# A change to a kernel

A Trainium2 kernel in Tile. Each change is traced through the code before it is run; then its result is given, and at the end why.

## The inputs

From the reference program:

~~~python
D_MODEL = 1024
BATCH = 1
SEQ = 256
DEPTH = 2
N_MIXERS = 2
N_A = (DEPTH + 1) // 2
N_B = DEPTH // 2
LRU_WIDTH = D_MODEL
N_LRU_BLOCKS = 4
LRU_BLOCK = LRU_WIDTH // N_LRU_BLOCKS
CONV_WIDTH = 4
LRU_C = 8.0
A_MIN = 0.9
A_MAX = 0.999
HEAD_DIM = 64
N_HEADS = D_MODEL // HEAD_DIM
Q_BLOCK = 128
D_FF = int(math.ceil(8 * D_MODEL / 3 / 256)) * 256
RMS_EPS = 1e-6
DEPTH_2 = 1
MOBA_HEADS = 8
MOBA_HEAD_DIM = 64
MOBA_BLOCK = 256
MOBA_TOPK = 3
MOBA_Q_CHUNK = 64
DIFF_HEADS = 4
DIFF_HEAD_DIM = 64
ATTN_Q_BLOCK = 128
ROPE_THETA = 10000.0
N_GROUPS = 4
EXPERTS_PER_GROUP = 8
N_EXPERTS = N_GROUPS * EXPERTS_PER_GROUP
EXPERT_TOPK = 2
D_EXPERT = 512
NORM_EPS = 1e-6
NEG_INF = -1e30
MOBA_WIDTH = MOBA_HEADS * MOBA_HEAD_DIM
DIFF_QK_WIDTH = DIFF_HEADS * 2 * DIFF_HEAD_DIM
DIFF_V_WIDTH = DIFF_HEADS * 2 * DIFF_HEAD_DIM
_SEGMENTS = (MOBA_WIDTH, MOBA_WIDTH, MOBA_WIDTH, DIFF_QK_WIDTH, DIFF_QK_WIDTH, DIFF_V_WIDTH, D_MODEL, D_MODEL)
IN_WIDTH = sum(_SEGMENTS)
def setup_inputs(seed=0):
    out = dict(first_inputs(seed))
    for name, value in second_inputs(seed + 1).items():
        if name != "x":
            out[name + "_2"] = value
    return out
def setup_inputs(seed=0):
    import zlib
    import numpy as np
    out = dict(_drawn_inputs(seed))
    spreads = {}
    factors = {'lru_gate_b': 8.0,
     'b_ada_2': 3.224,
     'norm1_g_2': 8.0,
     'lambda_q1_2': 8.0,
     'lambda_k1_2': 8.0,
     'lambda_k2_2': 8.0,
     'diff_subln_g_2': 8.0,
     'norm2_g_2': 5.242,
     'b_group_2': 7.684,
     'b_expert_2': 8.0,
     'final_g_2': 2.949}
    for name, (base, spread) in spreads.items():
        noise = np.random.default_rng([zlib.crc32(name.encode()), seed]).standard_normal(out[name].shape)
        drawn = base * np.exp(spread * noise) if base else spread * noise
        out[name] = jnp.asarray(drawn.astype(out[name].dtype))
    for name, factor in factors.items():
        out[name] = (out[name] * factor).astype(out[name].dtype)
    return out
~~~

## The kernel

This version passes the check below. Parts that the changes do not touch are left out, as marked.

~~~python
import math
from contextlib import ExitStack
import concourse.bass as bass
import concourse.tile as tile
from concourse import mybir
from concourse.bass import ds
from concourse._compat import with_exitstack
F32 = mybir.dt.float32
F32R = mybir.dt.float32r
AF = mybir.ActivationFunctionType
ALU = mybir.AluOpType
PSUM = bass.MemoryType.PSUM
P = 128
S = 256
D = 1024
NC_D = D // P
D_FF = 2816
EPS = 1e-6
BIG = 1e30
NE = 32
CAP = 64
FCH = [(0, 512), (512, 512), (1024, 512), (1536, 512), (2048, 384), (2432, 384)]
LAM_INIT = 0.8 - 0.6 * math.exp(0.0)
IN2 = [
    ("qm", 0), ("km", 512), ("vm", 1024), ("qd", 1536), ("kd", 2048), ("vd", 2560),
    ("gm0", 3072), ("gd0", 4096), ("gm1", 3584), ("gd1", 4608),
]
RING = 16
AHEAD = 4
SPLIT_AHEAD = 4
PK = {}
_n = 0
for _name, _w in (
    ("mix0", 8), ("mix1", 8), ("ffn0", 8), ("ffn1", 8), ("b_in", 16), ("conv_w", 32),
    ("conv_b", 8), ("gate_b", 16), ("lam", 8), ("norm1", 8), ("norm2", 8), ("b_ada", 48),
    ("c", 8),
):
    PK[_name] = (_n, _w)
    _n += _w
PK_W = _n
RW = {}
_n = 0
for _name, _w in (
    ("b_out", 1024), ("final_norm", 1024), ("g1", 1024), ("g2", 1024), ("final_g", 1024),
    ("subln", 128), ("lq1", 64), ("lk1", 64), ("lq2", 64), ("lk2", 64), ("b_router", 40),
):
    RW[_name] = (_n, _w)
    _n += _w
RW_W = _n
CS = {"ident": (0, 128), "cos": (128, 128), "sin": (256, 128), "iota": (384, CAP + 1)}
CS_W = 384 + CAP + 1
CR = {n: (128 * i, 128) for i, n in enumerate(("ident", "negz", "negc", "ntri", "nones", "slow", "ones"))}
CR_W = 128 * len(CR)
class Stream:
    def __init__(self, k, units):
        self.k = k
        self.units = units
        self.raws = {}
        self.parts = {}
        self.loaded = 0
        self.done = 0
        self.pos = 0
        self.ahead = AHEAD
        self.gated = {}
    def load(self, upto):
        k = self.k
        while self.loaded < min(upto, len(self.units)):
            name, srcs, kc, cols, _ = self.units[self.loaded]
            t = k.big(F32, f"w{self.loaded}")
            v = t[:, : kc * cols].rearrange("p (k n) -> p k n", k=kc)
            for k0, k1, ap in srcs:
                k.nc.sync.dma_start(v[:, k0:k1, :], ap)
            self.raws[self.loaded] = v
            self.loaded += 1
    def pump(self, upto=None, most=2):
# ... lines 76 to 78 left out
        while self.pos < min(end, 2 * len(self.units)) and (upto is not None or n < most):
            i, half = divmod(self.pos, 2)
            self.pos += 1
            _, _, kc, cols, hl = self.units[i]
            if not hl:
                continue
            n += 1
            self.load(i + 1)
            if half == 0:
                H, L = k.big(F32R, f"w{i}H"), k.big(F32R, f"w{i}L")
                self.parts[i] = tuple(x[:, : kc * cols].rearrange("p (k n) -> p k n", k=kc) for x in (H, L))
            mid = (kc + 1) // 2
            s = slice(0, mid) if half == 0 else slice(mid, kc)
            raw, (H, L) = self.raws[i][:, s, :], (x[:, s, :] for x in self.parts[i])
            if self.units[i][0] in self.gated:
                g = self.gated[self.units[i][0]][:, None, :].to_broadcast(list(raw.shape))
                nc.gpsimd.tensor_tensor(raw, raw, g, op=ALU.mult)
            nc.scalar.copy(H, raw)
            nc.vector.tensor_tensor(L, raw, H.bitcast(F32), op=ALU.subtract)
            if half == 1:
                del self.raws[i]
    def take(self, name):
        i = self.done
        assert self.units[i][0] == name, (self.units[i][0], name)
        self.done += 1
        self.load(i + 1 + self.ahead)
        if not self.units[i][4]:
            return self.raws.pop(i)
        self.pump(2 * i + 2)
        return self.parts.pop(i)
class Side:
    def __init__(self, st):
        self.st, self.now, self.queue = st, 0, []
    def spawn(self, gen, delay=0):
        item = [self.now + delay, gen]
        self.queue.append(item)
        if delay == 0:
            self.step(item)
        return item
    def finish(self, *items):
        for item in items:
            if any(x is item for x in self.queue):
                self.queue = [x for x in self.queue if x is not item]
                for _ in item[1]:
                    pass
    def step(self, item):
        try:
            while item[0] <= self.now:
                item[0] = self.now + next(item[1])
        except StopIteration:
            self.queue = [x for x in self.queue if x is not item]
    def run(self):
        for item in list(self.queue):
            if item[0] <= self.now:
                self.step(item)
    def tick(self):
        self.now += 1
        self.run()
        self.st.pump()
    def flush(self):
        while self.queue:
            self.now = max(self.now + 1, min(x[0] for x in self.queue))
            self.run()
class Operand:
    def __init__(self, H, L, chunks):
        self.H, self.L = (x.rearrange("p (c t) -> p c t", c=chunks) for x in (H, L))
        self.parts = (self.H, self.L)
        self.late = {}
    def write_later(self, item, ts, cs):
        for t in ts:
            for c in cs:
                self.late[t, c] = item
    def need(self, side, ts, cs):
        for t in ts:
            for c in cs:
                item = self.late.pop((t, c), None)
                if item is not None:
                    side.finish(item)
class Kern:
    def __init__(self, ctx, tc, A):
        self.tc, self.nc, self.A = tc, tc.nc, A
        pool = lambda name, bufs=1, **kw: ctx.enter_context(tc.tile_pool(name=name, bufs=bufs, **kw))
        self.ringp = pool("ring", RING)
        self.one = pool("one", 1)
        self.t4p = pool("t4", 10)
        self.t2p = pool("t2", 6)
        self.smp = pool("sm", 6)
        self.psp = pool("ps", 8, space=PSUM)
        self.uid = 0
    def nm(self, s):
        self.uid += 1
        return f"{s}_{self.uid}"
    def big(self, dt, name):
        return self.ringp.tile([P, 2048], dt, tag="ring", name=self.nm(name))
    def t4(self, dt=F32, name="t4"):
        return self.t4p.tile([P, 1024], dt, tag="t4", name=self.nm(name))
    def t2(self, dt=F32, name="t2", tag="t2", bufs=None):
        w = 512 if tag == "t2" else 256
        return self.t2p.tile([P, w], dt, tag=tag, name=self.nm(name), bufs=bufs)
    def sm(self, w=1, name="sm", dt=F32, tag=None, bufs=None):
        return self.smp.tile([P, w], dt, tag=tag or f"sm{w}", name=self.nm(name), bufs=bufs)
    def ps(self, name="ps"):
        return self.psp.tile([P, 512], F32, tag="ps", name=self.nm(name))
    def mm(self, out, lhsT, rhs, start, stop, skip=False):
        self.nc.tensor.matmul(out, lhsT, rhs, start=start, stop=stop, skip_group_check=skip)
    def mm3(self, out, lH, lL, rH, rL, start, stop):
        self.mm(out, lH, rH, start, False)
        self.mm(out, lH, rL, False, False)
        self.mm(out, lL, rH, False, stop)
    def pk(self, name, i=0, n=1):
        o, _ = PK[name]
        return self.pkt[:, o + i : o + i + n]
    def row(self, name, tile_):
        o, w = RW[name]
        self.nc.sync.dma_start(tile_, self.A["rows"][:, o : o + w].partition_broadcast(P))
    def sumsq(self, src, acc, scale=1.0 / 32):
        junk = self.t2(name="junk")
        self.nc.scalar.activation(junk[:, : src.shape[-1]], src, AF.Square, scale=scale, accum_out=acc)
    def rsqrt(self, parts, eps=EPS):
        nc = self.nc
        ms, r = self.sm(name="ms"), self.sm(name="rs", tag="rs")
        if parts.shape[-1] == 2:
            nc.vector.tensor_scalar(ms, parts[:, 0:1], parts[:, 1:2], eps, op0=ALU.add, op1=ALU.add)
        else:
            nc.vector.tensor_scalar(ms, parts, eps, None, op0=ALU.add)
        nc.gpsimd.tensor_tensor(r, ms, self.mhalf, op=ALU.pow)
        return r
    def rstd(self, src):
        ss = self.sm(2, name="ss")
        for h in range(2):
            self.sumsq(src[:, 512 * h : 512 * h + 512], ss[:, h : h + 1])
        return self.rsqrt(ss)
    def new_xT(self, name):
        return Operand(self.big(F32R, name + "H"), self.big(F32R, name + "L"), NC_D)
    def to_T(self, src, t, xT, g, bias=None, halves=(0, 1)):
        nc = self.nc
        H, L = xT.parts
        for b in halves:
            p = self.ps("pT")
            for i in range(4):
                c = b * 4 + i
                nc.tensor.transpose(p[:, i * P : (i + 1) * P], src[:, c * P : (c + 1) * P], self.ident)
            for i in range(4):
                c = b * 4 + i
# ... lines 223 to 226 left out
    def tok_mm(self, out, xT, cs, t, W, first, last):
        xT.need(self.side, [t], cs)
        (xH, xL), (WH, WL) = xT.parts, W
        n = len(cs)
        for i, c in enumerate(cs):
            s = slice(t * P, (t + 1) * P)
            self.mm3(out, xH[:, c, s], xL[:, c, s], WH[:, i, :], WL[:, i, :], first and i == 0, last and i == n - 1)
def weight_units(A):
    U = []
    def add(name, ap, kc, cols, hl=True):
        U.append((name, [(0, kc, ap)], kc, cols, hl))
    def rows(w, r0, nr, c0, ncol):
        return w[r0 : r0 + nr, c0 : c0 + ncol].rearrange("(k p) n -> p k n", p=P)
    w = A["lru_w_in"][0]
    gw = A["lru_gate_w"][0]
    def gates(n):
        srcs = [(2 * g, 2 * g + 2, gw[g, n].rearrange("(k p) d -> p k d", p=P)) for g in range(2)]
        U.append((f"lg{n}", srcs, 4, 256, True))
    for n in range(4):
        add(f"lr{n}", rows(w, 0, D, D + 256 * n, 256), 8, 256)
        if n:
            gates(n - 1)
    for n in range(4):
        add(f"lu{n}", rows(w, 0, D, 256 * n, 256), 8, 256)
        if n == 0:
            gates(3)
    w = A["lru_w_out"][0]
    for kh in range(2):
        for nh in range(2):
            add(f"lo{kh}{nh}", rows(w, kh * 512, 512, nh * 512, 512), 4, 512)
    ada = A["w_ada_2"][0]
    def mod(cb):
        for kh in range(2):
            add(f"ad{cb}{kh}", rows(ada, kh * 512, 512, cb * 512, 512), 4, 512, False)
    def ffn(l):
        wi, wo = A["ffn_w_in"][l], A["ffn_w_out"][l]
        def out(j):
            f0, fw = FCH[j]
            for nh in range(2):
                add(f"fo{l}{j}{nh}", rows(wo, f0, fw, nh * 512, 512), fw // P, 512)
        for j, (f0, fw) in enumerate(FCH):
            for gu in range(2):
                for kh in range(2):
# ... lines 270 to 284 left out
        for nh in range(2):
# ... lines 286 to 292 left out
        for nh in range(2):
            add(f"p{name}{nh}", rows(A[f"w_proj_{name}_2"][0], 0, 512, nh * 512, 512), 4, 512)
    w = A["w_out_2"][0]
    for kh in range(2):
        for nh in range(2):
            add(f"bo{kh}{nh}", rows(w, kh * 512, 512, nh * 512, 512), 4, 512)
    for q in range(NE // 2):
        for name in ("gate", "up"):
            for kh in range(2):
                for j in range(2):
                    add(f"{name}{q}{kh}{j}", rows(A[f"w_{name}_2"][0, 2 * q + j], kh * 512, 512, 0, 512), 4, 512, False)
        for nh in range(2):
# ... lines 305 to 308 left out
def two_blocks_kernel(ctx, tc, A, out, stop=None):
# ... lines 310 to 314 left out
    cst = k.one.tile([P, CS_W], F32, tag="cst", name="cst")
    con = lambda name: cst[:, CS[name][0] : CS[name][0] + CS[name][1]]
    k.ident = con("ident")
    k.pkt = k.one.tile([P, PK_W], F32, tag="pk", name="pkt")
    xres = k.one.tile([P, 2, D], F32, tag="xres", name="xres")
    nc.sync.dma_start(k.pkt, A["params"])
    nc.sync.dma_start(xres[:, 0, :], A["x"][0, 0:P, :])
    nc.sync.dma_start(cst[:, 0:P], A["consts"][:, 0:P])
    nc.sync.dma_start(xres[:, 1, :], A["x"][0, P : 2 * P, :])
    k.mhalf = k.one.tile([P, 1], F32, tag="mhalf", name="mhalf")
    nc.gpsimd.memset(k.mhalf, -0.5)
    st.load(2)
    def dump():
        for t in range(2):
            nc.sync.dma_start(out[0, t * P : (t + 1) * P, :], xres[:, t, :])
    def act_set(name):
        tc.keep_in_program_order(nc.scalar.preload_act_table_set(name))
    def feat_mm(W, kc, f, mov):
        p = k.ps("pf")
        o = p[:, 0:256]
        (WH, WL), (mH, mL) = W, mov
        for i in range(kc):
            s = slice(f * P, (f + 1) * P)
            k.mm3(o, WH[:, i, s], WL[:, i, s], mH[:, i, :], mL[:, i, :], i == 0, i == kc - 1)
        return o
    def x_mm(W, f):
        xT.need(side, range(2), range(8))
        return feat_mm(W, 8, f, xT.parts)
    def tok_block(names, xT, cols, each, tfirst=False):
# ... lines 344 to 354 left out
        for kh in range(2):
            W = st.take(names[kh])
# ... lines 357 to 363 left out
    def out_proj(prefix, yT, each):
        acc = [[None, None], [None, None]]
        for nh in range(2):
            W = st.take(f"{prefix}0{nh}")
# ... lines 368 to 377 left out
    def add_res(t, nh, p):
        s = slice(nh * 512, (nh + 1) * 512)
        nc.vector.tensor_tensor(xres[:, t, s], p, xres[:, t, s], op=ALU.add)
    def residual_norm(g):
        xT, rs, ss = k.new_xT("x"), [None, None], [None, None]
        def each(t, nh, p):
            add_res(t, nh, p)
            s = slice(nh * 512, (nh + 1) * 512)
            if nh == 0:
                ss[t] = k.sm(2, "ss")
            k.sumsq(xres[:, t, s], ss[t][:, nh : nh + 1])
            if nh == 1:
                rs[t] = k.rsqrt(ss[t])
            def later():
                k.to_T(xres[:, t, :], t, xT, g, halves=(nh,))
                yield 0
            xT.write_later(spawn(later(), 1), [t], range(4 * nh, 4 * nh + 4))
        return xT, rs, each
    lam = k.pk("lam", 0, 8)
    e8, s8, q8, a8, sp2 = (k.sm(8, n, tag=f"l{n}", bufs=1) for n in ("e", "s", "q", "a", "sp2"))
    hb = k.sm(16, "hb", bufs=1)
    nc.scalar.activation(e8, lam, AF.Abs)
    nc.scalar.activation(e8, e8, AF.Exp, scale=-1.0)
# ... lines 401 to 415 left out
    for t in range(2):
        r = k.rstd(xres[:, t, :])
        xn = k.t4(name="xn")
        nc.vector.tensor_scalar(xn, xres[:, t, :], r, None, op0=ALU.mult)
        k.to_T(xn, t, xT, k.pk("mix0", 0, 8))
    st.pump(2)
    recs = {}
    Tall, hall = k.big(F32, "T"), k.big(F32, "h")
    def rec_block(n):
        W = st.take(f"lr{n}")
        rc = k.t4(name="rc")[:, : 2 * 259].rearrange("p (f t) -> p f t", f=2)
        rec = k.t2(name="rec").rearrange("p (f t) -> p f t", f=2)
        rH = k.t2(F32R, name="rH").rearrange("p (f t) -> p f t", f=2)
        rL = k.t2(F32R, name="rL").rearrange("p (f t) -> p f t", f=2)
        nc.gpsimd.memset(rc[:, :, 0:3], 0.0)
        for f in range(2):
            c = 2 * n + f
# ... lines 433 to 438 left out
            nc.scalar.copy(rH[:, f, :], rec[:, f, :])
            nc.gpsimd.tensor_tensor(rL[:, f, :], rec[:, f, :], rH[:, f, :].bitcast(F32), op=ALU.subtract)
            tick()
        recs[n] = (rec, rH, rL)
    def gate_block(n):
        WH, WL = st.take(f"lg{n}")
        rec, rH, rL = recs.pop(n)
        T, ig = (x[:, n * 512 : (n + 1) * 512] for x in (Tall, hall))
        for f in range(2):
            c = 2 * n + f
            s = slice(f * 256, (f + 1) * 256)
            for g, dst in ((0, T), (1, ig)):
                W = (WH[:, 2 * g : 2 * g + 2, :], WL[:, 2 * g : 2 * g + 2, :])
# ... lines 452 to 456 left out
    def recurrence(ns):
        sqs = []
        for n in ns:
            sqs.append(k.t2(name="sq"))
            nc.scalar.activation(sqs[-1], Tall[:, n * 512 : (n + 1) * 512], AF.Sqrt)
        act_set("gelu_apprx_tanh_and_others")
        for n, sq in zip(ns, sqs):
            T, h = (x[:, n * 512 : (n + 1) * 512] for x in (Tall, hall))
            R = k.t2(name="R")
            nc.gpsimd.tensor_tensor(h, h, sq, op=ALU.mult)
            nc.vector.tensor_scalar(R, T, 1.0, None, op0=ALU.add)
            nc.vector.reciprocal(R, R)
            nc.vector.tensor_scalar(T, R, 2.0, -1.0, op0=ALU.mult, op1=ALU.add)
            nc.gpsimd.tensor_tensor(h, h, R, op=ALU.mult)
            yield 1
            for f in range(2):
# ... lines 473 to 475 left out
    def gelu_block(n):
        W = st.take(f"lu{n}")
        for f in range(2):
            c = 2 * n + f
            o = x_mm(W, f)
            gl = k.t2(name="gl")[:, 0:256]
            nc.scalar.activation(gl, o, AF.Gelu_apprx_tanh, bias=k.pk("b_in", c))
            def product(c=c, gl=gl):
                side.finish(first if c < 6 else last)
                h = hall[:, c * 256 : (c + 1) * 256]
                nc.vector.tensor_tensor(gl, gl, h, op=ALU.mult)
                nc.scalar.copy(yT.H[:, c, :], gl)
                nc.vector.tensor_tensor(yT.L[:, c, :], gl, yT.H[:, c, :].bitcast(F32), op=ALU.subtract)
                yield 0
# ... lines 490 to 492 left out
    cr = k.one.tile([P, CR_W], F32R, tag="cr", name="cr")
    conr = lambda name: cr[:, CR[name][0] : CR[name][0] + CR[name][1]]
    for n in range(4):
        rec_block(n)
# ... lines 497 to 502 left out
    for n in range(1, 4):
        gelu_block(n)
    crf = k.t4(name="crf")[:, 0:CR_W]
    nc.sync.dma_start(crf, A["consts_r"])
    nc.scalar.copy(cr, crf)
    bo = k.t4(name="bo")
    k.row("b_out", bo)
    for t in range(2):
        nc.gpsimd.tensor_tensor(xres[:, t, :], xres[:, t, :], bo, op=ALU.add)
    xT, rs, each = residual_norm(k.pk("ffn0", 0, 8))
    out_proj("lo", yT, each)
# ... lines 514 to 516 left out
    csil = k.one.tile([P, 8], F32, tag="csil", name="csil")
# ... lines 518 to 520 left out
    modT = k.one.tile([P, 48], F32, tag="modT", name="modT")
    gates = {}
    for name, cb in (("g1", 4), ("g2", 10)):
        gates[name] = k.one.tile([P, D], F32, tag=name, name=name) if name == "g2" else k.t4(name=name)
        k.row(name, gates[name])
    def modulation(cb, raws):
        acc = k.t2(name="adacc")
        for kh in range(2):
            for i in range(4):
                c = csil[:, 4 * kh + i : 4 * kh + i + 1]
                if kh == 0 and i == 0:
                    nc.vector.tensor_scalar(acc, raws[kh][:, i, :], c, None, op0=ALU.mult)
                else:
# ... lines 534 to 552 left out
    def ffn(l, xT, rs, each):
        acc = [[None, None], [None, None]]
        nj = len(FCH)
        hT = {}
        def out_chunk(j):
            h = hT.pop(j)
            n = FCH[j][1] // P
            for nh in range(2):
                W = st.take(f"fo{l}{j}{nh}")
                for t in range(2):
                    if j == 0:
                        acc[t][nh] = k.ps("acc")
                    k.tok_mm(acc[t][nh], h, range(n), t, W, j == 0, False)
                    tick()
        def hidden_T(j, t, h):
            n = FCH[j][1] // P
            pT = k.ps("hT")
            for i in range(n):
                nc.tensor.transpose(pT[:, i * P : (i + 1) * P], h[:, i * P : (i + 1) * P], k.ident)
            pv = pT[:, : n * P].rearrange("p (c t) -> p c t", c=n)
            hv, lv = (x[:, :n, t * P : (t + 1) * P] for x in hT[j].parts)
            nc.scalar.copy(hv, pv)
            nc.vector.tensor_tensor(lv, pv, hv.bitcast(F32), op=ALU.subtract)
            yield 0
# ... lines 577 to 579 left out
            def gate(t, p):
                sg[t] = k.t2(name="sg")
                nc.scalar.activation(sg[t][:, :fw], p[:, :fw], AF.Silu, scale=rs[t])
            def up(t, p):
                h = sg[t][:, :fw]
                nc.vector.scalar_tensor_tensor(h, p[:, :fw], rs[t], h, op0=ALU.mult, op1=ALU.mult)
                hT[j].write_later(spawn(hidden_T(j, t, h), 1), [t], range(fw // P))
# ... lines 587 to 608 left out
    def token_factors():
        pr = k.ps("rbc")
        for t in range(2):
            dg = k.t2(name="dg")[:, 0:P]
            nc.vector.tensor_scalar(dg, k.ident, rs[t], None, op0=ALU.mult)
            k.mm(pr[:, t * P : (t + 1) * P], conr("nones").bitcast(F32), dg, t == 0, t == 1, True)
        nc.vector.tensor_scalar(rbc, pr[:, 0:256], -1.0, None, op0=ALU.mult)
        yield 0
    def v_block(nh):
        def each(t, p):
            nc.scalar.activation(vt[:, t, nh * 512 : (nh + 1) * 512], p, AF.Copy, scale=rs[t])
            if nh == 0 and t == 1:
                spawn(token_factors())
        tok_block([f"av{nh}{kh}" for kh in range(2)], xT, 512, each, tfirst=nh == 0)
    oT = k.new_xT("o")
# ... lines 624 to 665 left out
    def qk_group(g):
        qk2 = k.t4(name="qk").rearrange("p (i f t) -> p i f t", i=2, f=2)
        for qk in range(2):
            W = st.take(f"aq{g}{qk}")
            for f in range(2):
                o = x_mm(W, f)
                nc.vector.scalar_tensor_tensor(qk2[:, qk, f, :], o, 0.125 if qk == 0 else 1.0, rbc, op0=ALU.mult, op1=ALU.mult)
                tick()
        for f in range(2):
            oT.write_later(spawn(head_pair(2 * g + f, qk2[:, 0, f, :], qk2[:, 1, f, :]), 1 + 2 * f), range(2), [2 * g + f])
# ... lines 676 to 686 left out
    geff = [None, *(k.one.tile([P, 8], F32, tag=f"geff{i}", name=f"geff{i}") for i in (1, 2))]
# ... lines 688 to 692 left out
    def between_blocks(t, nh, p):
# ... lines 694 to 717 left out
        def later():
            for hb in range(2):
                to_T_mod(xn, t, xTb, geff[1], modT[:, 0:8], hb)
            yield 0
        xTb.write_later(spawn(later(), 2), [t], range(8))
    def to_T_mod(src, t, xT, g, b, hb):
        p = k.ps("pT")
        for i in range(4):
# ... lines 726 to 744 left out
    nlam = k.one.tile([P, 1], F32, tag="nlam", name="nlam")
    sub_g = k.one.tile([P, 128], F32, tag="subg", name="subg")
    k.row("subln", sub_g)
    def lambda_():
        lq = lqk[:, 0:256].rearrange("p (i two d) -> p i two d", i=2, two=2)
        l2 = k.sm(2, "l2")
        lprod = lqk[:, 256:384].rearrange("p (i d) -> p i d", i=2)
        nc.vector.tensor_tensor(lprod, lq[:, :, 0, :], lq[:, :, 1, :], op=ALU.mult)
        nc.vector.tensor_reduce(l2, lprod, axis=mybir.AxisListType.X, op=ALU.add)
        nc.scalar.activation(l2, l2, AF.Exp)
        nc.vector.tensor_tensor(nlam, l2[:, 1:2], l2[:, 0:1], op=ALU.subtract)
        nc.vector.tensor_scalar(nlam, nlam, -LAM_INIT, None, op0=ALU.add)
        nc.vector.tensor_scalar(sub_g, sub_g, 1.0 - LAM_INIT, None, op0=ALU.mult)
        yield 0
# ... lines 759 to 761 left out
    def rotated(name, dst, scale, tfirst=False):
        def each(t, p):
            pv = p.rearrange("p (h d) -> p h d", h=8)
            rot, swp = k.t2(name="rot"), k.t2(name="swp")
            rv, sv = (x.rearrange("p (h d) -> p h d", h=8) for x in (rot, swp))
            nc.vector.tensor_tensor(rv, pv, cos[:, t : t + 1, :].to_broadcast([P, 8, 64]), op=ALU.mult)
            for a, b in ((0, 32), (32, 0)):
                nc.vector.tensor_tensor(sv[:, :, a : a + 32], pv[:, :, b : b + 32], sin[:, t : t + 1, a : a + 32].to_broadcast([P, 8, 32]), op=ALU.mult)
            nc.gpsimd.tensor_tensor(rot, rot, swp, op=ALU.add)
            def later():
                pT = k.ps("rT")
                for i in range(4):
                    nc.tensor.transpose(pT[:, i * P : (i + 1) * P], rot[:, i * P : (i + 1) * P], k.ident)
                nc.scalar.activation(dst[:, :, t * P : (t + 1) * P], pT.rearrange("p (c t) -> p c t", c=4), AF.Copy, scale=scale)
                yield 0
            qk_late.append(spawn(later(), 2))
        tok_block([f"b{name}{kh}" for kh in range(2)], xT, 512, each, tfirst)
    def values(name, v):
        tok_block([f"b{name}{kh}" for kh in range(2)], xT, 512, lambda t, p: nc.scalar.copy(v[:, t, :], p))
    SEG = ((0, 128), (128, 384))
    def softmaxes(qT, kT, c):
# ... lines 783 to 789 left out
        for hp in range(2):
            for i, s in enumerate((slice(0, 128), slice(256, 384))):
                k.mm(zz[hp][:, s], conr("ident"), conr("negc"), False, i == 1, True)
        for hp in range(2):
            z = zz[hp]
            nm, ss = k.sm(2, "nm"), k.sm(2, "ss")
            e = k.t2(name="e")
            for i, (a, b) in enumerate(SEG):
                nc.vector.tensor_reduce(nm[:, i : i + 1], z[:, a:b], axis=mybir.AxisListType.X, op=ALU.max, negate=True)
                nc.scalar.activation(e[:, a:b], z[:, a:b], AF.Exp, bias=nm[:, i : i + 1], accum_out=ss[:, i : i + 1])
# ... lines 800 to 802 left out
    def weights_T(e):
        pT = k.ps("wT")
        for i in range(3):
            nc.tensor.transpose(pT[:, i * P : (i + 1) * P], e[:, i * P : (i + 1) * P], k.ident)
        w = k.t2(name="wT")
        nc.scalar.copy(w[:, 0:384], pT[:, 0:384])
        return w
    moT = Operand(*(k.t4(F32R, "mo" + x) for x in "HL"), 4)
    def moba_pair(c):
        got = softmaxes(qm, km, c)
        for e, rr in got:
            for i, (a, b) in enumerate(SEG):
                nc.vector.tensor_scalar(e[:, a:b], e[:, a:b], rr[:, i : i + 1], None, op0=ALU.mult)
        yield 3
# ... lines 817 to 826 left out
    def diff_head(h):
        (e1, r1), (e2, r2) = softmaxes(qd, kd, h)
        nc.vector.tensor_scalar(r2, r2, nlam, None, op0=ALU.mult)
        for i, (a, b) in enumerate(SEG):
            nc.vector.tensor_scalar(e1[:, a:b], e1[:, a:b], r1[:, i : i + 1], None, op0=ALU.mult)
            nc.vector.scalar_tensor_tensor(e1[:, a:b], e2[:, a:b], r2[:, i : i + 1], e1[:, a:b], op0=ALU.mult, op1=ALU.add)
# ... lines 833 to 835 left out
        hs_ = slice(h * P, (h + 1) * P)
        p = k.ps("od")
        k.mm(p[:, 0:P], w[:, 0:128], vd[:, 0, hs_], True, False, True)
        k.mm(p[:, P : 2 * P], w[:, 128:256], vd[:, 0, hs_], False, False, True)
        k.mm(p[:, P : 2 * P], w[:, 256:384], vd[:, 1, hs_], False, True, True)
        ss, r = k.sm(2, "ss"), k.sm(2, "r2")
        for t in range(2):
            k.sumsq(p[:, t * P : (t + 1) * P], ss[:, t : t + 1], 1.0)
        nc.vector.tensor_scalar(ss, ss, 1.0 / P, EPS, op0=ALU.mult, op1=ALU.add)
        nc.gpsimd.tensor_tensor(r, ss, k.mhalf.to_broadcast([P, 2]), op=ALU.pow)
        od = k.t2(name="od")[:, 0:256].rearrange("p (t d) -> p t d", t=2)
        for t in range(2):
            nc.vector.scalar_tensor_tensor(od[:, t, :], p[:, t * P : (t + 1) * P], r[:, t : t + 1], sub_g, op0=ALU.mult, op1=ALU.mult)
        yield 1
        pT = k.ps("onT")
        for t in range(2):
            nc.tensor.transpose(pT[:, t * P : (t + 1) * P], od[:, t, :], k.ident)
        nc.scalar.copy(doT.H[:, h, :], pT[:, 0:256])
        nc.vector.tensor_tensor(doT.L[:, h, :], pT[:, 0:256], doT.H[:, h, :].bitcast(F32), op=ALU.subtract)
    vm, vd = k.big(F32, "v").rearrange("p (i t n) -> i p t n", i=2, t=2)
    qm, km = k.big(F32, "qkm").rearrange("p (i c t) -> i p c t", i=2, c=4)
# ... lines 857 to 865 left out
    moT.need(side, range(2), range(4))
    doT = Operand(*(k.t4(F32R, "do" + x) for x in "HL"), 4)
    for h in range(4):
        doT.write_later(spawn(diff_head(h), 2 + 3 * h), range(2), [h])
    gate = {}
    for name in ("gm0", "gd0", "gm1", "gd1"):
        g = gate[name] = k.t4(name="gate").rearrange("p (t n) -> p t n", t=2)
        tok_block([f"b{name}{kh}" for kh in range(2)], xT, 512, lambda t, p: nc.scalar.activation(g[:, t, :], p, AF.Tanh, scale=0.5))
    mT = k.new_xT("m")
    for kh in range(2):
        for nh in range(2):
            st.gated[f"bo{kh}{nh}"] = gates["g1"][:, nh * 512 : (nh + 1) * 512]
    def proj(name, nh, o, each):
        W = st.take(f"p{name}{nh}")
        for t in range(2):
            p = k.ps("y")
            k.tok_mm(p, o, range(4), t, W, True, True)
            each(t, p)
            tick()
    def merged_T(nh, t, m):
        pT = k.ps("mT")
        for i in range(4):
            nc.tensor.transpose(pT[:, i * P : (i + 1) * P], m[:, i * P : (i + 1) * P], k.ident)
        pv = pT.rearrange("p (c t) -> p c t", c=4)
        hv, lv = (x[:, 4 * nh : 4 * nh + 4, t * P : (t + 1) * P] for x in mT.parts)
        nc.scalar.activation(hv, pv, AF.Copy, scale=0.5)
        nc.vector.scalar_tensor_tensor(lv, pv, 0.5, hv.bitcast(F32), op0=ALU.mult, op1=ALU.subtract)
        yield 0
    for nh in range(2):
        def moba_out(t, p):
            g = gate[f"gm{nh}"][:, t, :]
            nc.vector.scalar_tensor_tensor(g, g, 1.0, p, op0=ALU.add, op1=ALU.mult)
        proj("moba", nh, moT, moba_out)
    for nh in range(2):
        def diff_out(t, p):
            g, m = gate[f"gd{nh}"][:, t, :], gate[f"gm{nh}"][:, t, :]
            nc.vector.scalar_tensor_tensor(g, g, 1.0, p, op0=ALU.add, op1=ALU.mult)
            nc.vector.tensor_tensor(m, m, g, op=ALU.add)
            mT.write_later(spawn(merged_T(nh, t, m), 1), [t], range(4 * nh, 4 * nh + 4))
        proj("diff", nh, doT, diff_out)
    wr = k.one.tile([P, 8, 40], F32, tag="wr", name="wr")
    nc.sync.dma_start(wr, A["w_router"].rearrange("p (c n) -> p c n", c=8))
    br = k.one.tile([P, 40], F32, tag="br", name="br")
    k.row("b_router", br)
    xrH, xrL = ([k.t4(F32R, "xr" + n) for t in range(2)] for n in "HL")
    sh2 = modT[:, 24:32]
    rs2 = [None, None]
    def router_row():
        p = k.ps("shw")
        for c in range(8):
            k.mm(p[0:40, 0:1], wr[:, c, :], sh2[:, c : c + 1], c == 0, c == 7)
        col = k.sm(1, "shw")
        nc.vector.tensor_copy(col[0:40, :], p[0:40, 0:1])
        yield 1
        p = k.ps("shw")
        k.mm(p[:, 0:40], col[0:40, 0:1].to_broadcast([40, P]), k.ident[0:40, 0:40], True, True)
        nc.vector.tensor_tensor(br, br, p[:, 0:40], op=ALU.add)
    spawn(router_row(), 1)
    ss2, lT = [None, None], [None, None]
    lg = k.one.tile([P, 2, 40], F32, tag="lg", name="lg")
    routed = []
    def after_mix(t, nh, p):
# ... lines 928 to 931 left out
        if nh == 0:
            ss2[t] = k.sm(2, "ss")
        k.sumsq(xres[:, t, s], ss2[t][:, nh : nh + 1])
        if nh == 1:
            r = rs2[t] = k.rsqrt(ss2[t])
        def later():
            pT = k.ps("pT")
            for i in range(4):
                c = 4 * nh + i
                nc.tensor.transpose(pT[:, i * P : (i + 1) * P], xres[:, t, c * P : (c + 1) * P], k.ident)
            hg = k.t2(name="hg")
            for i in range(4):
                c = 4 * nh + i
                o, v = hg[:, i * P : (i + 1) * P], pT[:, i * P : (i + 1) * P]
                if i % 2:
                    nc.scalar.activation(o, v, AF.Copy, scale=geff[2][:, c : c + 1])
                else:
                    nc.vector.tensor_scalar(o, v, geff[2][:, c : c + 1], None, op0=ALU.mult)
            if nh == 1:
                nc.scalar.activation(xrH[t], xres[:, t, :], AF.Copy, scale=r)
                nc.vector.scalar_tensor_tensor(xrL[t], xres[:, t, :], r, xrH[t].bitcast(F32), op0=ALU.mult, op1=ALU.subtract)
            if nh == 0:
                lT[t] = k.ps("lT")
# ... lines 955 to 959 left out
            if nh == 0:
                return
            lS = k.t2(name="lT")
            nc.scalar.copy(lS[0:40, 0:P], lT[t][0:40, 0:P])
            if t == 0:
                yield 1
            pl = k.ps("lg")
            nc.tensor.transpose(pl[:, 0:40], lS[0:40, 0:P], k.ident[0:40, 0:40])
            nc.vector.scalar_tensor_tensor(lg[:, t, :], pl[:, 0:40], r, br, op0=ALU.mult, op1=ALU.add)
        routed.append(spawn(later(), 1))
    out_proj("bo", mT, after_mix)
    if stop == "mix2":
        side.flush()
        return dump()
    fg = k.t4(name="fg")
    k.row("final_g", fg)
    st.ahead = RING - 2
    st.load(st.done + st.ahead)
    side.finish(*routed)
    rt = k.t4(name="rt")
    off = [0]
    def cut(*shape):
        n = math.prod(shape)
        v = rt[:, off[0] : off[0] + n]
        off[0] += n
        names = "abc"[: len(shape)]
        return v.rearrange(f"p ({' '.join(names)}) -> p {' '.join(names)}", **dict(zip(names, shape))) if len(shape) > 1 else v
    iota, iota1 = con("iota")[:, 0:32], con("iota")[:, 1 : CAP + 1]
    U32 = mybir.dt.uint32
    gu, eu = (k.one.tile([P, 2, 8], U32, tag=n, name=n) for n in ("gu", "eu"))
# ... lines 990 to 1003 left out
    ar = k.one.tile([P, 2, 2, 32], F32R, tag="ar", name="ar")
# ... lines 1005 to 1007 left out
    for i in range(2):
        k.mm(p[:, 0:32], conr("slow"), ar[:, i, 0, :], i == 0, False, True)
        k.mm(p[:, 32:64], conr("slow"), ar[:, i, 1, :], False, False, True)
        k.mm(p[:, 32:64], conr("ones"), ar[:, i, 0, :], False, i == 1, True)
    arf = ar.bitcast(F32)
    both, place, wt, wto = cut(2, 32), cut(2, 32), cut(2, 32), cut(2, 32)
    nc.vector.tensor_tensor(both, arf[:, 0], arf[:, 1], op=ALU.add)
    nc.vector.scalar_tensor_tensor(place, p[:, 0:64].rearrange("p (t e) -> p t e", t=2), 1.0, both, op0=ALU.add, op1=ALU.mult)
    wtr = k.one.tile([P, 2, 2, 32], F32R, tag="wtr", name="wtr")
    n_over = k.one.tile([1, 1], mybir.dt.int32, tag="nover", name="n_over")
    def token_weights():
# ... lines 1019 to 1036 left out
        p = k.ps("over")
        k.mm(p[0:1, 0:1], over1, conr("ones")[:, 0:1].bitcast(F32), True, True)
        nc.vector.tensor_copy(n_over, p[0:1, 0:1])
    def dispatch(q):
        sel = k.t2(F32R, "sel", tag="sel", bufs=2).rearrange("p (t e c) -> p t e c", t=2, e=2)
        for t in range(2):
            nc.vector.tensor_tensor(
                sel[:, t], iota1[:, None, :].to_broadcast([P, 2, CAP]),
                place[:, t, 2 * q : 2 * q + 2, None].to_broadcast([P, 2, CAP]), op=ALU.is_equal)
        sel = sel.rearrange("p t e c -> p t (e c)")
        xs = k.t4(name="xs").rearrange("p (c s) -> p c s", c=8)
        for c4 in range(2):
            p = k.ps("xs")
            for i in range(4):
                c = 4 * c4 + i
                n = 0
                for x in (xrH, xrL):
                    for t in range(2):
                        k.mm(p[:, i * P : (i + 1) * P], x[t][:, c * P : (c + 1) * P], sel[:, t], i == 0 and n == 0, i == 3 and n == 3, True)
                        n += 1
            for i in range(4):
                c = 4 * c4 + i
                pv = p[:, i * P : (i + 1) * P]
                if i % 2:
                    nc.scalar.activation(xs[:, c, :], pv, AF.Identity, scale=geff[2][:, c : c + 1], bias=sh2[:, c : c + 1])
                else:
                    nc.vector.tensor_scalar(xs[:, c, :], pv, geff[2][:, c : c + 1], sh2[:, c : c + 1], op0=ALU.mult, op1=ALU.add)
        return xs, sel
    def places(q, sel):
        p = k.ps("sT")
        for t in range(2):
            nc.tensor.transpose(p[:, t * P : (t + 1) * P], sel[:, t].bitcast(F32), k.ident)
        n = 0
        for t in range(2):
            for h in range(2):
                k.mm(p[:, 256:258], sel[:, t], wtr[:, h, t, 2 * q : 2 * q + 2], False, n == 3, True)
                n += 1
        sT = k.t2(F32R, "sT", tag="sT", bufs=2)
        nc.vector.tensor_copy(sT[:, 0:256], p[:, 0:256])
        ws = k.sm(1, "wsl")
        for j in range(2):
            nc.vector.tensor_copy(ws[64 * j : 64 * j + 64, :], p[64 * j : 64 * j + 64, 256 + j : 257 + j])
        return sT, ws
    def experts_in(q, xs):
        hid = k.t2(name="hid")
        for name in ("gate", "up"):
            p = k.ps(name)
            for kh in range(2):
                W = [st.take(f"{name}{q}{kh}{j}") for j in range(2)]
                for i in range(4):
                    c = 4 * kh + i
                    for j in range(2):
                        k.mm(p[64 * j : 64 * j + 64, :], xs[:, c, j * CAP : (j + 1) * CAP], W[j][:, i, :], c == 0, c == 7, True)
            if name == "gate":
                nc.scalar.activation(hid, p, AF.Silu)
            else:
                nc.vector.tensor_tensor(hid, p, hid, op=ALU.mult)
        return hid
    def experts_out(q, hid, sT, ws):
        p = k.ps("hidT")
        for i in range(4):
            nc.tensor.transpose(p[:, i * P : (i + 1) * P], hid[:, i * P : (i + 1) * P], k.ident)
        hT = k.t2(name="hidT")
        nc.vector.tensor_copy(hT, p)
        for nh in range(2):
            s = slice(nh * 512, (nh + 1) * 512)
            p = k.ps("down")
            W = [st.take(f"down{q}{nh}{j}") for j in range(2)]
            for i in range(4):
                for j in range(2):
                    k.mm(p[64 * j : 64 * j + 64, :], hT[:, i * P + 64 * j : i * P + 64 * j + 64], W[j][:, i, :], i == 0, i == 3, True)
            o, oH, oL = k.t2(name="o"), k.t2(F32R, "oH"), k.t2(F32R, "oL")
            nc.vector.scalar_tensor_tensor(o, p, ws, gates["g2"][:, s], op0=ALU.mult, op1=ALU.mult)
            nc.scalar.copy(oH, o)
            nc.vector.tensor_tensor(oL, o, oH.bitcast(F32), op=ALU.subtract)
            for t in range(2):
                p = k.ps("comb")
                k.mm(p, sT[:, t * P : (t + 1) * P], oH, True, False)
                k.mm(p, sT[:, t * P : (t + 1) * P], oL, False, True)
                add_res(t, nh, p)
    def overflow():
        ctr = k.one.tile([P, 1], F32, tag="ctr", name="ctr")
        nc.vector.memset(ctr, 0.0)
        if 1:
            e=0
            h2T = [k.t4(name="h2T").rearrange("p (c t) -> p c t", c=4) for i in range(2)]
            for c in range(8):
                p = k.ps("h2T")
                for t in range(2):
                    for h, x in enumerate((xrH, xrL)):
                        k.mm(p[:, t * P : (t + 1) * P], x[t][:, c * P : (c + 1) * P], conr("ident"), t == 0 and h == 0, t == 1 and h == 1, True)
                nc.vector.tensor_scalar(h2T[c // 4][:, c % 4, :], p[:, 0:256], geff[2][:, c : c + 1], sh2[:, c : c + 1], op0=ALU.mult, op1=ALU.add)
            for z in range(2):
                t = k.t4(name="ow"); nc.vector.memset(t, 0.0)
            return
            hT = k.t4(name="ohT").rearrange("p (c t) -> p c t", c=4)
            for t in range(2):
                p = k.ps("ohT")
                for i in range(4):
                    nc.tensor.transpose(p[:, i * P : (i + 1) * P], hid[t][:, i * P : (i + 1) * P], k.ident)
                nc.vector.tensor_copy(hT[:, :, t * P : (t + 1) * P], p.rearrange("p (c t) -> p c t", c=4))
            oh, wc = k.t2(name="ooh")[:, 0:64], k.sm(2, "owc")
            ohv = oh.rearrange("p (t e) -> p t e", t=2)
            nc.vector.tensor_scalar(oh[:, 0:32], iota, ctr, None, op0=ALU.is_equal)
            nc.vector.tensor_tensor(ohv[:, 1, :], ohv[:, 0, :], wto[:, 1, :], op=ALU.mult)
            nc.vector.tensor_tensor(ohv[:, 0, :], ohv[:, 0, :], wto[:, 0, :], op=ALU.mult)
            nc.vector.tensor_reduce(wc, ohv, axis=mybir.AxisListType.X, op=ALU.add)
            p = [[k.ps("od") for nh in range(2)] for t in range(2)]
            for c in range(4):
                W = piece("w_down_2", c, 1024)
                for t in range(2):
                    for nh in range(2):
                        k.mm(p[t][nh], hT[:, c, t * P : (t + 1) * P], W[:, 0, nh * 512 : (nh + 1) * 512], c == 0, c == 3)
            for t in range(2):
                for nh in range(2):
                    s = slice(nh * 512, (nh + 1) * 512)
                    y, x = k.t2(name="oy"), xres[:, t, s]
                    nc.vector.scalar_tensor_tensor(y, p[t][nh], wc[:, t : t + 1], gates["g2"][:, s], op0=ALU.mult, op1=ALU.mult)
                    nc.vector.tensor_tensor(x, x, y, op=ALU.add)
            nc.vector.tensor_scalar(ctr, ctr, 1.0, None, op0=ALU.add)
    nq, QIF = NE // 2, 3
    xs, sel = dispatch(0)
    token_weights()
    sT, ws = places(0, sel)
    for q in range(nq):
        hid = experts_in(q, xs)
        if False:
            ET = mybir.EngineType
            rv = nc.values_load(n_over[0:1, 0:1], engines=(ET.PE, ET.DVE, ET.Activation, ET.Pool, ET.SP), min_val=0, max_val=512)
            with tc.If(rv > 0):
                overflow()
        if q + 1 < nq and q != QIF:
            xs, sel = dispatch(q + 1)
        experts_out(q, hid, sT, ws)
        if q == QIF:
            ET = mybir.EngineType
            rv = nc.values_load(n_over[0:1, 0:1], engines=(ET.PE, ET.DVE, ET.Activation, ET.Pool, ET.SP), min_val=0, max_val=512)
            with tc.If(rv > 0):
                overflow()
            xs, sel = dispatch(q + 1)
        if q + 1 < nq:
            sT, ws = places(q + 1, sel)
    for t in range(2):
        ss = k.sm(2, "ss")
        for nh in range(2):
            s = slice(nh * 512, (nh + 1) * 512)
            k.sumsq(xres[:, t, s], ss[:, nh : nh + 1])
        r = k.rsqrt(ss)
        o = k.t4(name="out")
        for nh in range(2):
            s = slice(nh * 512, (nh + 1) * 512)
            nc.vector.scalar_tensor_tensor(o[:, s], xres[:, t, s], r, fg[:, s], op0=ALU.mult, op1=ALU.mult)
            nc.sync.dma_start(out[0, t * P : (t + 1) * P, s], o[:, s])
_DIRECT = [
    "x", "lru_w_in", "lru_gate_w", "lru_w_out", "attn_w_qkv", "attn_w_o", "ffn_w_in", "ffn_w_out",
    "w_ada_2", "w_in_2", "w_proj_moba_2", "w_proj_diff_2", "w_out_2",
    "w_gate_2", "w_up_2", "w_down_2",
]
def _arrays(inputs):
    import numpy as np
    g = {n: np.asarray(v) for n, v in inputs.items()}
    got = {n: np.ascontiguousarray(g[n]) for n in _DIRECT}
    def feat(v):
        return np.reshape(v, (-1, P)).T
# ... lines 1201 to 1208 left out
    rowed = {
        "b_out": g["lru_b_out"][0], "final_norm": g["final_norm"], "g1": b[2048:3072], "g2": b[5120:6144],
        "final_g": g["final_g_2"], "subln": g["diff_subln_g_2"][0], "lq1": g["lambda_q1_2"][0],
        "lk1": g["lambda_k1_2"][0], "lq2": g["lambda_q2_2"][0], "lk2": g["lambda_k2_2"][0],
# ... lines 1213 to 1223 left out
    consts = {
        "ident": np.eye(P), "negz": np.where(i[:, None] >= i[None, :], -BIG, 0.0),
        "negc": np.where(i[None, :] > i[:, None], -BIG, 0.0), "ntri": np.where(i[:, None] >= i[None, :], -1.0, 0.0),
        "nones": -np.ones((P, P)), "slow": np.where(i[:, None] < i[None, :], 1.0, 0.0),
        "cos": two(cos, cos), "sin": two(-sin, sin), "iota": np.tile(np.arange(CAP + 1), (P, 1)), "ones": np.ones((P, P)),
# ... lines 1229 to 1232 left out
def kernel(**inputs):
    import concourse.bacc as _bacc
    import concourse.tile as _tile
    from concourse.bass_utils import run_bass_kernel_spmd as _run
    nc = _bacc.Bacc("TRN2", target_bir_lowering=False, num_devices=1)
    arrays, A = {}, {}
    for name, a in _arrays(inputs).items():
        arrays[f"in_{name}_dram"] = a
        A[name] = nc.dram_tensor(f"in_{name}_dram", a.shape, mybir.dt.from_np(a.dtype), kind="ExternalInput").ap()
    out = nc.dram_tensor("out_0_dram", (1, S, D), F32, kind="ExternalOutput").ap()
    with _tile.TileContext(nc) as tc:
        two_blocks_kernel(tc, A, out)
    r = _run(nc, [arrays], core_ids=[0])
    return r.results[0]["out_0_dram"]
~~~

## The check

Each version is built for the chip and then run in the instruction-level simulator with its race detector on. The run must end, and the outputs must be finite and agree with the reference within bounds. A version can fail by a data race, a semaphore race, a deadlock, NaN or inf, wrong values, a read of memory that it has not written, or a refusal by the build. The simulator fills memory that was never written with NaN and refuses most reads of bytes that still belong to an earlier tile. Tile gives a tile its slot at its first write; tiles of one tag take their slots in the order in which the code first writes them, while other ready work may be reordered; a deadlock over slots is found when the kernel is built.

## Change 1, to the kernel above

~~~diff
--- before.py
+++ after.py
@@ -1116,42 +1116,55 @@
                 add_res(t, nh, p)
     def overflow():
         ctr = k.one.tile([P, 1], F32, tag="ctr", name="ctr")
+        h2T = [k.t4(name="h2T").rearrange("p (c t) -> p c t", c=4) for i in range(2)]
+        hT = k.t4(name="ohT").rearrange("p (c t) -> p c t", c=4)
+        ow = k.t4(name="ow")
+        hid, oh, y = [k.t2(name="ohid") for t in range(2)], k.t2(name="ooh")[:, 0:64], k.t2(name="oy")
+        wc = k.sm(2, "owc")
+        pT = k.ps("oT")
+        po = [[k.ps("od") for nh in range(2)] for t in range(2)]
         nc.vector.memset(ctr, 0.0)
-        if 1:
-            e=0
-            h2T = [k.t4(name="h2T").rearrange("p (c t) -> p c t", c=4) for i in range(2)]
-            for c in range(8):
-                p = k.ps("h2T")
-                for t in range(2):
-                    for h, x in enumerate((xrH, xrL)):
-                        k.mm(p[:, t * P : (t + 1) * P], x[t][:, c * P : (c + 1) * P], conr("ident"), t == 0 and h == 0, t == 1 and h == 1, True)
-                nc.vector.tensor_scalar(h2T[c // 4][:, c % 4, :], p[:, 0:256], geff[2][:, c : c + 1], sh2[:, c : c + 1], op0=ALU.mult, op1=ALU.add)
-            for z in range(2):
-                t = k.t4(name="ow"); nc.vector.memset(t, 0.0)
-            return
-            hT = k.t4(name="ohT").rearrange("p (c t) -> p c t", c=4)
+        for c in range(8):
             for t in range(2):
-                p = k.ps("ohT")
+                for h, x in enumerate((xrH, xrL)):
+                    k.mm(pT[:, t * P : (t + 1) * P], x[t][:, c * P : (c + 1) * P], conr("ident"), t == 0 and h == 0, t == 1 and h == 1, True)
+            nc.vector.tensor_scalar(h2T[c // 4][:, c % 4, :], pT[:, 0:256], geff[2][:, c : c + 1], sh2[:, c : c + 1], op0=ALU.mult, op1=ALU.add)
+        with tc.For_i(0, NE, 1) as e:
+            def piece(w, k0, ncol):
+                kc = 1024 // ncol
+                t = ow.rearrange("p (k n) -> p k n", k=kc)
+                src = A[w][0, ds(e, 1)].rearrange("one a b -> (one a) b")
+                nc.gpsimd.dma_start(t, src[k0 * P : (k0 + kc) * P, :].rearrange("(k p) n -> p k n", p=P))
+                return t
+            for n, name in enumerate(("w_gate_2", "w_up_2")):
+                for kq in range(4):
+                    W = piece(name, 2 * kq, 512)
+                    for i in range(2):
+                        c = 2 * kq + i
+                        for t in range(2):
+                            k.mm(po[n][t], h2T[c // 4][:, c % 4, t * P : (t + 1) * P], W[:, i, :], c == 0, c == 7)
+            for t in range(2):
+                nc.scalar.activation(hid[t], po[0][t], AF.Silu)
+                nc.vector.tensor_tensor(hid[t], po[1][t], hid[t], op=ALU.mult)
+            for t in range(2):
                 for i in range(4):
-                    nc.tensor.transpose(p[:, i * P : (i + 1) * P], hid[t][:, i * P : (i + 1) * P], k.ident)
-                nc.vector.tensor_copy(hT[:, :, t * P : (t + 1) * P], p.rearrange("p (c t) -> p c t", c=4))
-            oh, wc = k.t2(name="ooh")[:, 0:64], k.sm(2, "owc")
+                    nc.tensor.transpose(pT[:, i * P : (i + 1) * P], hid[t][:, i * P : (i + 1) * P], k.ident)
+                nc.vector.tensor_copy(hT[:, :, t * P : (t + 1) * P], pT.rearrange("p (c t) -> p c t", c=4))
             ohv = oh.rearrange("p (t e) -> p t e", t=2)
             nc.vector.tensor_scalar(oh[:, 0:32], iota, ctr, None, op0=ALU.is_equal)
             nc.vector.tensor_tensor(ohv[:, 1, :], ohv[:, 0, :], wto[:, 1, :], op=ALU.mult)
             nc.vector.tensor_tensor(ohv[:, 0, :], ohv[:, 0, :], wto[:, 0, :], op=ALU.mult)
             nc.vector.tensor_reduce(wc, ohv, axis=mybir.AxisListType.X, op=ALU.add)
-            p = [[k.ps("od") for nh in range(2)] for t in range(2)]
             for c in range(4):
                 W = piece("w_down_2", c, 1024)
                 for t in range(2):
                     for nh in range(2):
-                        k.mm(p[t][nh], hT[:, c, t * P : (t + 1) * P], W[:, 0, nh * 512 : (nh + 1) * 512], c == 0, c == 3)
+                        k.mm(po[t][nh], hT[:, c, t * P : (t + 1) * P], W[:, 0, nh * 512 : (nh + 1) * 512], c == 0, c == 3)
             for t in range(2):
                 for nh in range(2):
                     s = slice(nh * 512, (nh + 1) * 512)
-                    y, x = k.t2(name="oy"), xres[:, t, s]
-                    nc.vector.scalar_tensor_tensor(y, p[t][nh], wc[:, t : t + 1], gates["g2"][:, s], op0=ALU.mult, op1=ALU.mult)
+                    x = xres[:, t, s]
+                    nc.vector.scalar_tensor_tensor(y, po[t][nh], wc[:, t : t + 1], gates["g2"][:, s], op0=ALU.mult, op1=ALU.mult)
                     nc.vector.tensor_tensor(x, x, y, op=ALU.add)
             nc.vector.tensor_scalar(ctr, ctr, 1.0, None, op0=ALU.add)
     nq, QIF = NE // 2, 3
~~~

### Trace

1. Hunks in order.
 - The head of `overflow` now creates `h2T` (2), `hT`, `ow` (tag t4); `hid` (2), `oh`, `y` (tag t2); `wc` (tag sm2); `pT` and four `po` (tag ps).
 - The `if 1:` stub with its early `return` and its two `ow` memsets goes. The c loop now uses one `pT` instead of eight `p` tiles.
 - A `tc.For_i(0, NE, 1)` with `piece` is added. It holds 12 `nc.gpsimd.dma_start` calls into `ow`, gate and up matmuls, Silu, and the product.
 - Transposes go into `pT`. The down matmuls go into `po`, and `y` is hoisted.
 - The call site (`q == QIF`, inside `tc.If(rv > 0)`) does not change.

2. Is every name in the revived code bound before use? `ds` is imported at the top, `iota` is `con("iota")[:, 0:32]`, and `wto` comes from `cut(2, 32)`. `gates["g2"]` is in the `one` pool, `xrH`/`xrL` are t4 lists, and `geff[2]` and `sh2` exist. `piece`, formerly undefined, is now defined inside the loop, before its first call. `e` is the loop variable. `wto` is written in `token_weights()` (body partly left out), called before the q loop. Nothing is unbound.

3. Slots of tag t4 (10 of 4096 B) when the If is reached, at q = 3. Live are `xrH` ×2, `xrL` ×2 (read by later `dispatch`), `fg` (read at the end) and `rt` (holds `place`, `wto`): 6. `xs` of q=3 is last read in `experts_in(3, xs)`, ahead of the If. `xs` of q=4 is created after the If because of `q != QIF`, and its first write follows in tag order. `g1` served the `bo` units, all taken in `out_proj("bo", …)`; `moT`, `doT` and the gate tiles ended earlier. Inside, `h2T` 2 + `hT` 1 + `ow` 1 = 4, so 6 + 4 = 10 of 10. It fits with nothing to spare. The stub is no evidence for this, since its `h2T` had no reader and could be released early; the count is what supports it. Left-out lines 990 to 1036 could hold a t4 tile, but any made there for `token_weights` would have its last use before q = 3.

4. Tag t2 (6 slots): `hid` 2 + `oh` + `y` = 4. `hid`, `hidT`, `o`, `oH`, `oL` of q=3 end in `experts_out(3)`. `sel` and `sT` have their own tags. Four of six, with none waiting on a tile released after the If. Tag sm2 has 6 slots, and `wc` takes one.

5. PSUM (8 banks): `pT` + 4 `po` = 5. The tiles of `experts_out(3)` are read before the If, and those of `dispatch(4)` come after. No cyclic hold is visible.

6. Does the single `pT` in the c loop stay correct? c=0: t=0,h=0 starts and clears the bank's bits on all four quadrants; t=0,h=1 adds; t=1,h=0 without start finds columns 128..255 clear and overwrites; t=1,h=1 adds. This is the PSUM idiom the Trainium skill describes: the first flag only on the first matmul in the bank, with disjoint columns. `tensor_scalar` then reads `pT[:, 0:256]`. At c=1 the starting matmul writes the same tile again, a write after read that Tile orders by its access history, likewise at c=7. `h2T[c // 4][:, c % 4, :]` covers 0..3 of each tile, so all 1024 columns of both are written.

7. Weight pieces. `w_gate_2` per expert is [1024, 512]: `kc` = 2, `ow` as [P, 2, 512], and rows `2*kq*128` to `(2*kq+2)*128`. For kq=0 that is 0:256, for kq=1 256:512, for kq=3 768:1024. `W[:, i, :]` belongs to c = 2kq+i. Right. `w_down_2` is [512, 1024]: `kc` = 1, rows c*128 to (c+1)*128 for c=0..3, and `W[:, 0, 0:512]`, `512:1024`. Right. `A[w][0, ds(e, 1)]` gives [1, a, b], folded to [a, b]. The DMA goes DRAM to SBUF in F32 without a cast, legal from GpSimd.

8. `ow` is one slot written 12 times per trip. Piece kq=1 must wait for the matmuls of kq=0: same tile, recorded accesses, so Tile emits that wait. Between trips, the down c=3 piece is read on TensorE and the next trip's gate piece overwrites it; the default back edge drains all engines with a barrier. That closes the loop-carried races on `ow`, `po`, `pT`, `hid`, `hT`, `oh`, `wc`, `y`, `ctr` alike.

9. Accumulation in `po`. Gate: `po[0][t]` and up: `po[1][t]`, each with start at c==0 and stop at c==7, one bank per tile, so the interleaving over t does no harm. Silu reads `po[0][t]`; the product reads `po[1][t]` and SBUF `hid[t]`, one PSUM input. Down restarts each bank at c==0 after those reads: for `po[1][0]` (t=1, nh=0) the last reader is the product for t=0, a recorded access. `hT` is read only after both transposes' copies. Operands are F32 against F32, N = 512, one bank.

10. Factors: trip e=0 has `ctr` 0 from the memset; the end of the trip adds 1, so trip 31 sees 31. `oh[:, 0:32]` is the one-hot, and columns 32:64 are written from it before columns 0:32 are overwritten. All 64 columns are written before the reduce to [P, 2]. No unwritten byte is read.

11. Is a tile created outside the loop but first written inside it a problem for slots? `hT`, `ow`, `hid`, `po`, `oh`, `y`, `wc` take slots at their first write in the loop body. Nothing else in the body asks for a new tile of these tags, so no request can wait for a release that comes after the back edge. With tiles made per trip there could have been such requests; here none remain. How the builder treats a For nested in an If, the Trainium skill does not say.

12. Values when the branch is skipped: the passing version's `overflow` never touched `xres`, yet agreed with the reference. Either the count is zero on these inputs, or the addition it lacked was negligible. If the loop does run, steps 6 to 10 compute the missing contribution. Either way the result holds.

13. Space: no tag, width or `bufs` changes, and `ctr` was already in `one`. No growth.

14. Weighing: no printed line yields a race, a wrong index or an unwritten read. The riskiest new demand is t4 at 10 of 10, closed by `if q + 1 < nq and q != QIF:`, which keeps the next `xs` out of the way. What remains is a slot deadlock in the build, through a hidden t4 holder or the nested loop. The forecast is a pass, with deadlock as the main alternative.

Verdict before the run: it passes the check (chance of passing: 64 in 100).

### Result

The version passed the check.

## Why change 1 passed

A near version deadlocked:

~~~text
DeadlockException: Deadlock detected!
Tile sel_1329_8247 (needed by I-8248, InstTensorTensor from kernel.py::1043) is waiting for a slot of tag 'sel' of pool 't2' (bufs=2); all of that tag's slots are held by sel_1275_7964, sel_1293_8075.
Tile h2T_1259_7902 (needed by I-7899, BassTileConditionalBlock from kernel.py::1174) is waiting for a slot of tag 't4' of pool 't4' (bufs=12); only 6 of that tag's slots are held (by fg_1102_7129, rt_1112_7149, xrH_1059_6892, xrH_1060_6893, xrL_1061_6894, xrL_1062_6895), but this control-flow block can't start until as many are free as its body uses.
[cut]
~~~

From that version to this one (the hunks that bear on the fault; 2 others are left out):

~~~diff
--- before.py
+++ after.py
@@ -161,5 +161,5 @@
         self.ringp = pool("ring", RING)
         self.one = pool("one", 1)
-        self.t4p = pool("t4", 12)
+        self.t4p = pool("t4", 10)
         self.t2p = pool("t2", 6)
         self.smp = pool("sm", 6)
@@ -1117,24 +1117,38 @@
     def overflow():
         ctr = k.one.tile([P, 1], F32, tag="ctr", name="ctr")
+        h2T = [k.t4(name="h2T").rearrange("p (c t) -> p c t", c=4) for i in range(2)]
+        hT = k.t4(name="ohT").rearrange("p (c t) -> p c t", c=4)
+        ow = k.t4(name="ow")
+        hid, oh, y = [k.t2(name="ohid") for t in range(2)], k.t2(name="ooh")[:, 0:64], k.t2(name="oy")
+        wc = k.sm(2, "owc")
+        pT = k.ps("oT")
+        po = [[k.ps("od") for nh in range(2)] for t in range(2)]
         nc.vector.memset(ctr, 0.0)
-        if 1:
-            e=0
-            h2T = [k.t4(name="h2T").rearrange("p (c t) -> p c t", c=4) for i in range(2)]
-            for c in range(8):
-                p = k.ps("h2T")
-                for t in range(2):
-                    for h, x in enumerate((xrH, xrL)):
-                        k.mm(p[:, t * P : (t + 1) * P], x[t][:, c * P : (c + 1) * P], conr("ident"), t == 0 and h == 0, t == 1 and h == 1, True)
-                nc.vector.tensor_scalar(h2T[c // 4][:, c % 4, :], p[:, 0:256], geff[2][:, c : c + 1], sh2[:, c : c + 1], op0=ALU.mult, op1=ALU.add)
-            for z in range(6):
-                t = k.t4(name="ow"); nc.vector.memset(t, 0.0)
-            return
-            hT = k.t4(name="ohT").rearrange("p (c t) -> p c t", c=4)
+        for c in range(8):
             for t in range(2):
-                p = k.ps("ohT")
+                for h, x in enumerate((xrH, xrL)):
+                    k.mm(pT[:, t * P : (t + 1) * P], x[t][:, c * P : (c + 1) * P], conr("ident"), t == 0 and h == 0, t == 1 and h == 1, True)
+            nc.vector.tensor_scalar(h2T[c // 4][:, c % 4, :], pT[:, 0:256], geff[2][:, c : c + 1], sh2[:, c : c + 1], op0=ALU.mult, op1=ALU.add)
+        with tc.For_i(0, NE, 1) as e:
+            def piece(w, k0, ncol):
+                kc = 1024 // ncol
+                t = ow.rearrange("p (k n) -> p k n", k=kc)
+                src = A[w][0, ds(e, 1)].rearrange("one a b -> (one a) b")
+                nc.gpsimd.dma_start(t, src[k0 * P : (k0 + kc) * P, :].rearrange("(k p) n -> p k n", p=P))
+                return t
+            for n, name in enumerate(("w_gate_2", "w_up_2")):
+                for kq in range(4):
+                    W = piece(name, 2 * kq, 512)
+                    for i in range(2):
+                        c = 2 * kq + i
+                        for t in range(2):
+                            k.mm(po[n][t], h2T[c // 4][:, c % 4, t * P : (t + 1) * P], W[:, i, :], c == 0, c == 7)
+            for t in range(2):
+                nc.scalar.activation(hid[t], po[0][t], AF.Silu)
+                nc.vector.tensor_tensor(hid[t], po[1][t], hid[t], op=ALU.mult)
+            for t in range(2):
                 for i in range(4):
-                    nc.tensor.transpose(p[:, i * P : (i + 1) * P], hid[t][:, i * P : (i + 1) * P], k.ident)
-                nc.vector.tensor_copy(hT[:, :, t * P : (t + 1) * P], p.rearrange("p (c t) -> p c t", c=4))
-            oh, wc = k.t2(name="ooh")[:, 0:64], k.sm(2, "owc")
+                    nc.tensor.transpose(pT[:, i * P : (i + 1) * P], hid[t][:, i * P : (i + 1) * P], k.ident)
+                nc.vector.tensor_copy(hT[:, :, t * P : (t + 1) * P], pT.rearrange("p (c t) -> p c t", c=4))
             ohv = oh.rearrange("p (t e) -> p t e", t=2)
             nc.vector.tensor_scalar(oh[:, 0:32], iota, ctr, None, op0=ALU.is_equal)
~~~

The tightest place is tag `t4`: ten slots from `self.t4p = pool("t4", 10)`. The near version's message names the holders when the conditional block is due: `fg`, `rt`, two `xrH`, two `xrL`, six in all. That leaves four, and the new body writes exactly four `t4` tiles: two `h2T`, one `hT`, one `ow`. One `ow` serves all twelve pieces of a trip because `piece` rearranges it instead of asking for a tile.

The near version had twelve slots, so six were free, but its body wrote two `h2T` and six tiles in `for z in range(6):`, eight in all. The rule, from the message, is that the block "can't start until as many are free as its body uses". Eight exceeds six, although none of those tiles had a reader. The message gives no count for the body; eight comes from the code.

The `sel` line is likely a consequence: `dispatch` after the block writes `sel`, but the matmuls that read it write PSUM tiles, which queue behind the block's PSUM tiles in tag order, so `sel_1275_7964` and `sel_1293_8075` stay held.

In the kernel before this change, `for z in range(2):` gave 2 + 2 = 4 against 10 - 6 = 4. The line `if q + 1 < nq and q != QIF:` keeps the next `xs` off the six.

On a chip. No chip run of this version is shown, and a pass in the simulator leaves that open.

The trace in hindsight. The forecast was right. Step 3 decided it: six holders plus four new tiles is 10 of 10, and its six are the six that the message prints. False in step 3: "The stub is no evidence for this, since its `h2T` had no reader and could be released early". The near stub's tiles had no reader either, yet six free slots did not let its block start; so the old stub, with 2 + 2 = 4 tiles on four free slots, was evidence.

The result settles the doubts over a hidden `t4` holder in the left-out lines (steps 3 and 14) and over a For inside an If (step 11). Step 12 guessed why the stub agreed with the reference; whether the loop ran at all is not shown.

To carry over. When the body of a Tile conditional block gains or loses tiles, count every tile that the body first writes under a tag, even those without a reader, against the slots left by the tiles held across the block.
